# Two-layer transformer with differential attention, retention, dense and mixture-of-experts feed-forward

A Trainium2 kernel in raw Bass, and a series of changes to it. Each change is traced through the code, then its result is given.

The kernel is hand-scheduled: each engine runs its own program, and counting semaphores order them. The sync engine streams weights into `raw`; the scalar engine rounds each unit into `wh`, the vector engine writes the remainder into `wl`, and the tensor engine forms each product with these weights from three matmuls in the eight banks of `ps`. Each layer's `mixers` projects in ten groups, rotates queries and keys with temporaries in `xs`, runs both attentions, then gates and projects the result. Layer 0 adds a dense feed-forward; layer 1 runs eight experts in a hardware loop, two per trip, plus up to three overflow passes, gathering tokens by selection matmuls and adding results back into `h`. On the vector engine `link` attaches a `dchain` increment to an instruction and waits for it.

## The inputs

The reference program's inputs, by name, type and shape:

~~~text
x: float32 [1, 256, 1024]
positions: int32 [1, 256]
attn_norm: float32 [2, 1024]
w_in: float32 [2, 1024, 5120]
da_q_norm: float32 [2, 64]
da_k_norm: float32 [2, 64]
lam_q1: float32 [2, 64]
lam_k1: float32 [2, 64]
lam_q2: float32 [2, 64]
lam_k2: float32 [2, 64]
da_subln: float32 [2, 128]
w_proj_da: float32 [2, 512, 1024]
w_proj_ret: float32 [2, 512, 1024]
w_out: float32 [2, 1024, 1024]
ffn_norm: float32 [2, 1024]
dense_w1: float32 [1, 1024, 2816]
dense_w3: float32 [1, 1024, 2816]
dense_w2: float32 [1, 2816, 1024]
w_router: float32 [1, 1024, 8]
moe_w1: float32 [1, 8, 1024, 2816]
moe_w3: float32 [1, 8, 1024, 2816]
moe_w2: float32 [1, 8, 2816, 1024]
~~~

## The kernel

This version passes the check below. Parts that the changes do not touch are left out, as marked.

~~~python
import math
from contextlib import ExitStack
import numpy as np
import concourse.bass as bass
from concourse import mybir
F32 = mybir.dt.float32
F32R = mybir.dt.float32r
I32 = mybir.dt.int32
U32 = mybir.dt.uint32
ALU = mybir.AluOpType
ACT = mybir.ActivationFunctionType
AX = mybir.AxisListType
P = 128
SEQ = 256
TT = SEQ // P
D = 1024
KC = D // P
DEPTH = 2
HEADS = 4
HD = 64
VD = 128
AW = HEADS * VD
IN_W = 5120
FF = 2816
FC = FF // P
E = 8
EPS = 1e-6
DA_SCALE = HD ** -0.5
DA_THETA, RET_THETA = 500000.0, 10000.0
DA_HALF, RET_HALF = HD // 8, HD // 2
NF = DA_HALF + RET_HALF
MASKED = -1.0e30
UNIT = 2048
RAW, SPLIT = 6, 3
SLICES = FF // 256
IN_GROUPS = IN_W // 512
MIX_UNITS = 2 * IN_GROUPS + 4 + 4
FFN_UNITS = 2 * SLICES + FC // 2
MIX_BASE = [0, MIX_UNITS + FFN_UNITS]
DENSE_BASE = MIX_UNITS
MOE_BASE = MIX_BASE[1] + MIX_UNITS
OVER_BASE = MOE_BASE + E * FFN_UNITS
AHEAD = 2
ZQK, ZV, ZR, ZRV, ZG = 0, 2048, 3072, 4096, 5120
SGA, SGB = 6144, 8192
QKT, RETT = 10240, 12288
RIN = 13312
MIX_WORDS = RIN + HEADS * 384
# ... lines 49 to 63 left out
def build(nc, x, positions, attn_norm, w_in, da_q_norm, da_k_norm, lam_q1, lam_k1, lam_q2, lam_k2,
# ... lines 65 to 67 left out
    with ctx:
        def sb(name, shape, dt=F32):
            return ctx.enter_context(nc.sbuf_tensor(name, shape, dt))
        def sem(name):
            return ctx.enter_context(nc.semaphore(name))
# ... lines 73 to 75 left out
        def over(name, words, dt=F32):
            t = nc.alloc_sbuf_tensor_at(name, [P, words], dt, offset=place[0])
            place[0] += 4 * words
            return t
# ... lines 80 to 153 left out
        ps = ctx.enter_context(nc.psum_tensor("ps", [P, 8, 512], F32))
# ... lines 155 to 173 left out
        in_evac = sem("in_evac")
        zqk_ready = sem("zqk_ready")
        zr_ready = sem("zr_ready")
        silu_ready = sem("silu_ready")
        zt_tr = sem("zt_tr")
        zt_cp = sem("zt_cp")
        ret_s = sem("ret_s")
        ret_w = sem("ret_w")
# ... lines 182 to 194 left out
        yt_lo = sem("yt_lo")
        proj_evac = sem("proj_evac")
        m_ready = sem("m_ready")
        mt_tr = sem("mt_tr")
# ... lines 199 to 225 left out
        sc_done = sem("sc_done")
        h_add = sem("h_add")
        stored = sem("stored")
        w_in_v = [w_in[l].rearrange("(c p) n -> p c n", p=P) for l in range(DEPTH)]
# ... lines 230 to 234 left out
        def mixer_unit(l, u):
            if u < 2 * IN_GROUPS:
                g, half = divmod(u, 2)
                return [w_in_v[l][:, half * 4 + 2 * a:half * 4 + 2 * a + 2, g * 512:(g + 1) * 512] for a in (0, 1)]
            u -= 2 * IN_GROUPS
            if u < 4:
                v = (pr_v if u < 2 else pd_v)[l]
                n = u % 2
                return [v[:, 2 * a:2 * a + 2, n * 512:(n + 1) * 512] for a in (0, 1)]
            n, half = divmod(u - 4, 2)
            return [wo_v[l][:, half * 4 + 2 * a:half * 4 + 2 * a + 2, n * 512:(n + 1) * 512] for a in (0, 1)]
        def ffn_unit(w1, w3, w2, slot, u):
            if u < 2 * SLICES:
                j, half = divmod(u, 2)
                to = raw[:, slot, :].rearrange("p (c w n) -> p c w n", c=4, w=2)
                return [(to[:, :, a, :], w[:, half * 4:half * 4 + 4, j * 256:(j + 1) * 256])
                        for a, w in ((0, w1), (1, w3))]
            c = 2 * (u - 2 * SLICES)
            return [(raw[:, slot, a * D:(a + 1) * D], w2[:, c + a, :]) for a in (0, 1)]
        class Units:
            def __init__(self, base, i=None, per=0, raw_slots=RAW):
                self.base, self.i, self.per, self.raw_slots = base, i, per, raw_slots
                assert i is None or (per % raw_slots == 0 and per % SPLIT == 0)
            def at(self, const, per):
                return const if self.i is None else const + self.i * per
            def count(self, j):
                return self.at(self.base + j + 1, self.per)
            def before(self, j, n):
                c = self.base + j + 1 - n
                return None if self.i is None and c < 1 else self.at(c, self.per)
            def split_slot(self, j):
                return (self.base + j) % SPLIT
            def raw_slot(self, j):
                return (self.base + j) % self.raw_slots
            def landed(self, j):
                n, s = self.base + j, self.raw_slot(j)
                if self.raw_slots == RAW:
                    c = n // RAW + 1
                else:
                    c = len([m for m in range(OVER_BASE) if m % RAW == s])
                    c += len([m for m in range(OVER_BASE, n + 1) if m % SPLIT == s])
                return self.at(32 * c, 32 * (self.per // self.raw_slots))
        def load_unit(eng, U, j, pairs):
            v = U.before(j, U.raw_slots)
            if v is not None:
                eng.wait_ge(lo_ready, v)
            for to, of in pairs:
                eng.dma_start(to, of).then_inc(landed[U.raw_slot(j)], 16)
        def split_hi(act, U, j):
            act.wait_ge(landed[U.raw_slot(j)], U.landed(j))
            v = U.before(j, SPLIT)
            if v is not None:
                act.wait_ge(unit_used, v)
            nc.scalar.activation(wh[:, U.split_slot(j), :], raw[:, U.raw_slot(j), :], ACT.Copy).then_inc(hi_ready, 1)
        def split_lo(dve, U, j):
            dve.wait_ge(hi_ready, U.count(j))
            v = U.before(j, SPLIT)
            if v is not None:
                dve.wait_ge(unit_used, v)
            s = U.split_slot(j)
            nc.vector.tensor_tensor(wl[:, s, :], raw[:, U.raw_slot(j), :], wh[:, s, :].bitcast(F32),
                                    ALU.subtract).then_inc(lo_ready, 1)
        def product(o, xh, xl, bh, bl, start, stop):
            nc.tensor.matmul(o, xh, bh, start=start, stop=False)
            nc.tensor.matmul(o, xh, bl, start=False, stop=False)
            return nc.tensor.matmul(o, xl, bh, start=False, stop=stop)
        def gemm_unit(pe, U, j, outs, xT, chunks, start, stop):
            pe.wait_ge(lo_ready, U.count(j))
            s = U.split_slot(j)
            for a, c in enumerate(chunks):
                for o, cols in outs:
                    last = product(o, xT[0][:, c, cols], xT[1][:, c, cols],
                                   wh[:, s, a * 512:(a + 1) * 512], wl[:, s, a * 512:(a + 1) * 512],
                                   start and a == 0, stop and a == len(chunks) - 1)
            last.then_inc(unit_used, 1)
        tok = [slice(t * P, (t + 1) * P) for t in range(TT)]
# ... lines 311 to 313 left out
        def mx(off, words):
            return mix[:, off:off + words]
        block = ctx.enter_context(nc.Block())
        @block.sync
        def _(sp):
            sp.dma_start(h[:, :, :], x[0].rearrange("(t p) d -> p t d", p=P)).then_inc(x_in, 16)
            for l in range(DEPTH):
                U = Units(MIX_BASE[l])
# ... lines 322 to 324 left out
                if l == 0:
                    U = Units(DENSE_BASE)
                    for u in range(FFN_UNITS):
                        load_unit(sp, U, u, ffn_unit(*dn_v, U.raw_slot(u), u))
            with sp.Fori(0, E // 2) as i:
                U = Units(MOE_BASE, i, 2 * FFN_UNITS)
# ... lines 331 to 337 left out
            with sp.If(n_over > 0):
                with sp.Fori(0, n_over) as k:
                    e = sp.value_load(otab[0:1, bass.ds(k + 8, 1)], min_val=0, max_val=E - 1)
                    U = Units(OVER_BASE, k, FFN_UNITS, SPLIT)
                    w = [v[e] for v in me_v]
                    for u in range(FFN_UNITS):
                        load_unit(sp, U, u, ffn_unit(*w, U.raw_slot(u), u))
            sp.wait_ge(h_add, n_over * 4 + 4 * E)
            sp.dma_start(out[0].rearrange("(t p) d -> p t d", p=P), h[:, :, :]).then_inc(stored, 16)
            sp.wait_ge(stored, 16)
        @block.gpsimd
        def _(pool):
            nc.gpsimd.memset(nhalf[:, :], -0.5).then_inc(pool_const, 1)
            nc.gpsimd.memset(ones[:, :], 1.0).then_inc(pool_const, 1)
            pool.wait_ge(pool_const, 2)
            widths = [2, 32, 8, 4, 4, 2] * DEPTH
            for n, w in enumerate(widths):
                pool.wait_ge(ms_ready, n + 1)
                nc.gpsimd.tensor_tensor(rst[:, 0:w], ssq[:, 0:w], nhalf[:, 0:w], ALU.pow).then_inc(rs_ready, 1)
        @block.scalar
        def _(act):
# ... lines 359 to 381 left out
            nc.scalar.activation(lame[:, :, :], lams[:, :, :], ACT.Exp).then_inc(lam_exp, 1)
            nc.scalar.activation(wr_h[:, :, :], wr[:, :, :], ACT.Copy).then_inc(wr_hi, 1)
            split_to = [0]
            def split_until(U, j):
                while split_to[0] <= U.base + j:
                    split_hi(act, Units(0), split_to[0])
                    split_to[0] += 1
            def norm_stage(n, gain):
                if n == 0:
                    act.wait_ge(x_in, 16)
                else:
                    act.wait_ge(h_ready, n)
                for t in range(TT):
                    nc.scalar.activation(xs3[:, t, :], h[:, t, :], ACT.Square, accum_out=ssq[:, t:t + 1])\
                        .then_inc(sq_done, 1)
                for r in range(4):
                    act.wait_ge(xt_tr, 4 * n + r + 1)
                    for a in range(2):
                        c = 2 * r + a
                        ins = nc.scalar.activation(XT_h[:, c, :], ps[:, 4 + r, a * SEQ:(a + 1) * SEQ], ACT.Copy,
                                                   scale=gain[:, c:c + 1])
                    ins.then_inc(xt_hi, 1)
            def mixers(l):
                U = Units(MIX_BASE[l])
                split_until(U, AHEAD - 1)
                norm_stage(2 * l, g_attn[:, l, :])
                def evac(g):
                    act.wait_ge(unit_used, U.count(2 * g + 1))
                    acc = ps[:, 2 * (g % 2):2 * (g % 2) + 2, :]
                    if g < 2:
                        to = mx(ZQK, 2048).rearrange("p (t n) -> p t n", t=TT)[:, :, g * 512:(g + 1) * 512]
                    elif g < 6:
                        to = mx((ZV, ZR, ZRV, ZG)[g - 2], 1024).rearrange("p (t n) -> p t n", t=TT)
                    else:
                        a = (g - 6) % 2
                        to = mx((SGA, SGB)[(g - 6) // 2], 2048)\
                            .rearrange("p (t n) -> p t n", t=TT)[:, :, a * 512:(a + 1) * 512]
                    if g == 5:
                        nc.scalar.activation(mx(RIN, 1024).rearrange("p (t n) -> p t n", t=TT), acc, ACT.Sigmoid)
                    nc.scalar.activation(to, acc, ACT.Copy if g < 6 else ACT.Sigmoid).then_inc(in_evac, 1)
                qkT = mx(QKT, 2048).rearrange("p (r n) -> p r n", r=4)
                retT = mx(RETT, 1024).rearrange("p (r n) -> p r n", r=2)
                for g in range(IN_GROUPS):
                    if g > 0:
                        evac(g - 1)
                    if g == 9:
                        for r in range(6):
                            act.wait_ge(zt_tr, 6 * l + r + 1)
                            nc.scalar.activation(qkT[:, r] if r < 4 else retT[:, r - 4], ps[:, 4 + r % 4, :],
                                                 ACT.Copy).then_inc(zt_cp, 1)
                    split_until(U, 2 * g + 1 + AHEAD)
                evac(IN_GROUPS - 1)
                e0 = mx(ZR, 1024).rearrange("p (a n) -> p a n", a=8)
                e1 = mx(ZQK, 2048).rearrange("p (a n) -> p a n", a=8)
                s0 = ps[:, 0:2, :].rearrange("p b (h n) -> p (b h) n", h=4)
                s1 = ps[:, 2:6, :].rearrange("p b (h n) -> p (b h) n", h=2)
                for t, (e, s) in enumerate(((e0, s0), (e1, s1))):
                    act.wait_ge(nb_ready, 2 * l + t + 1)
                    for a in range(8):
                        ins = nc.scalar.activation(e[:, a], s[:, a], ACT.Exp, bias=nbs[:, t, a:a + 1],
                                                   scale=DA_SCALE, accum_out=sms[:, t, a:a + 1])
                        ins.then_inc(exp_done, 1)
                pdT = mx(QKT, 1536).rearrange("p (r n) -> p r n", r=3)
                for r in range(3):
                    act.wait_ge(pd_tr, 3 * l + r + 1)
                    nc.scalar.activation(pdT[:, r], ps[:, (0, 2, 3)[r], :], ACT.Copy).then_inc(pd_cp, 1)
                for t in range(TT):
                    act.wait_ge(da_o, 2 * l + t + 1)
                    if t == 0:
                        act.wait_ge(yr_ready, l + 1)
                    nc.scalar.activation(mx(RIN + 512 * t, 512), ps[:, (1, 4)[t], :], ACT.Square).then_inc(osq, 1)
                for r in range(4):
                    act.wait_ge(yt_tr, 4 * l + r + 1)
                    c, bank = ((4, 6), (6, 7), (0, 4), (2, 5))[r]
                    src = ps[:, bank, :].rearrange("p (a n) -> p a n", a=2)
                    nc.scalar.activation(XT_h[:, c:c + 2, :], src, ACT.Copy,
                                         scale=1.0 if r < 2 else g_subs[:, l:l + 1]).then_inc(yt_hi, 1)
                for u in range(4):
                    split_until(U, 2 * IN_GROUPS + u + AHEAD)
                for r in range(4):
                    act.wait_ge(mt_tr, 4 * l + r + 1)
                    nc.scalar.activation(XT_h[:, 2 * r:2 * r + 2, :],
                                         ps[:, 4 + r, :].rearrange("p (a n) -> p a n", a=2), ACT.Copy)\
                        .then_inc(mt_hi, 1)
                split_until(U, MIX_UNITS - 1)
            def sigmoid_slice(products, bank, buf):
                act.wait_ge(unit_used, products)
                nc.scalar.activation(buf, bank, ACT.Sigmoid).then_inc(sig_done, 1)
            def dense():
                split_until(Units(DENSE_BASE), AHEAD - 1)
                norm_stage(1, g_ffn[:, 0, :])
                def sigm(j):
                    b = 2 * (j % 2)
                    sigmoid_slice(Units(DENSE_BASE).count(2 * j + 1), ps[:, b:b + 2, 0:256],
                                  sgm[:, (j % 2) * 512:(j % 2 + 1) * 512].rearrange("p (t n) -> p t n", t=TT))
                def hi(j):
                    act.wait_ge(g_tr, j + 1)
                    nc.scalar.activation(gT3[0][:, 2 * j:2 * j + 2, :],
                                         ps[:, 4 + j % 2, :].rearrange("p (a n) -> p a n", a=2), ACT.Copy)\
                        .then_inc(g_hi, 1)
                for j in range(SLICES):
# ... lines 483 to 499 left out
            act.wait_ge(hn_full, 1)
            nc.scalar.activation(hn_h[:, :], xs[:, :], ACT.Copy).then_inc(hn_hi, 1)
            act.wait_ge(te_in, 1)
            nc.scalar.activation(te[:, :], tdf[:, :], ACT.Exp).then_inc(te_out, 1)
            def gather_hi(p, b):
                act.wait_ge(st_tr, p + 1)
                nc.scalar.activation(selT[:, b * SEQ:(b + 1) * SEQ], ps[:, 4, 0:SEQ], ACT.Copy).then_inc(st_cp, 1)
                for r in range(2):
                    act.wait_ge(gat, p * 4 + r + 1)
                    nc.scalar.activation(XT_h[:, 4 * r:4 * r + 4, tok[b]],
                                         ps[:, 6 + r, :].rearrange("p (c n) -> p c n", c=4), ACT.Copy)\
                        .then_inc(gat_hi, 1)
            def sigm(U, j0, j):
                sigmoid_slice(U.count(j0 + 2 * j + 1), ps[:, j % 2, 0:256], moe_sgm[:, (j % 2) * 256:(j % 2 + 1) * 256])
            def hi(q, j):
                act.wait_ge(g_tr, q * SLICES + j + 1)
                nc.scalar.activation(moe_gT3[0][:, 2 * j:2 * j + 2, :],
                                     ps[:, 4 + j % 2, 0:256].rearrange("p (a n) -> p a n", a=2), ACT.Copy)\
                    .then_inc(g_hi, 1)
            def expert(p, b, U, j0, first, last_split, gather_next):
# ... lines 520 to 540 left out
                act.wait_ge(unit_used, U.count(j0 + FFN_UNITS - 1))
                nc.scalar.activation(xs3[:, b, :].rearrange("p (a n) -> p a n", a=2), ps[:, 2:4, :], ACT.Copy)\
                    .then_inc(y_cp, 1)
            with act.Fori(0, E // 2) as i:
                U = Units(MOE_BASE, i, 2 * FFN_UNITS)
# ... lines 546 to 553 left out
        def _(pe):
            pe.wait_ge(consts_in, 16 * NLOADS)
            def transpose(o, i):
                return nc.tensor.transpose(o, i, ident[:, :])
            def norm_stage(n):
                pe.wait_ge(xs_ready, n + 1)
                for r in range(4):
                    for a in range(2):
                        for t in range(TT):
                            c = 2 * r + a
                            last = transpose(ps[:, 4 + r, a * SEQ + t * P:a * SEQ + (t + 1) * P],
                                             xs3[:, t, c * P:(c + 1) * P])
                    last.then_inc(xt_tr, 1)
            def mixers(l):
                U = Units(MIX_BASE[l])
# ... lines 569 to 571 left out
                for g in range(IN_GROUPS):
# ... lines 573 to 580 left out
                    if g == 8:
                        pe.wait_ge(zqk_ready, l + 1)
                        for r in range(6):
                            if r == 4:
                                pe.wait_ge(zr_ready, l + 1)
                            if r >= 4:
                                pe.wait_ge(zt_cp, 6 * l + r - 3)
                            for a in range(2):
                                for t in range(TT):
                                    src = zqk[:, t, (2 * r + a) * P:(2 * r + a + 1) * P] if r < 4 else \
                                        zr[:, t, (2 * (r - 4) + a) * P:(2 * (r - 4) + a + 1) * P]
                                    last = transpose(ps[:, 4 + r % 4, (a * 2 + t) * P:(a * 2 + t + 1) * P], src)
                            last.then_inc(zt_tr, 1)
                qkT = mx(QKT, 2048).rearrange("p (b n) -> p b n", b=8)
                retT = mx(RETT, 1024).rearrange("p (b n) -> p b n", b=4)
                pe.wait_ge(zt_cp, 6 * l + 6)
                for hd in range(HEADS):
                    rows = slice((hd % 2) * HD, (hd % 2 + 1) * HD)
                    q, k = retT[rows, hd // 2], retT[rows, 2 + hd // 2]
                    nc.tensor.matmul(ps[:, 4 + hd, 0:SEQ], k[:, 0:P], q, start=True, stop=True)
                    nc.tensor.matmul(ps[:, 4 + hd, SEQ:SEQ + P], k[:, P:SEQ], q[:, P:SEQ], start=True, stop=True)\
                        .then_inc(ret_s, 1)
                for t in range(TT):
                    n = P * (t + 1)
                    if t == 0:
                        pe.wait_ge(in_evac, IN_GROUPS * l + 9)
                    else:
                        pe.wait_ge(in_evac, IN_GROUPS * l + 10)
                        pe.wait_ge(ret_w, 4 * l + 2)
                    for hd in range(HEADS):
                        for c in range(2):
                            rows = slice(c * HD, (c + 1) * HD)
                            if t == 0:
                                o = ps[:, c, hd * P:(hd + 1) * P]
                            else:
                                o = ps[:, 2 + 2 * c + hd // 2, (hd % 2) * SEQ:(hd % 2 + 1) * SEQ]
                            last = nc.tensor.matmul(o, qkT[rows, hd, tok[t]], qkT[rows, 4 + hd, 0:n],
                                                    start=True, stop=True)
                            if hd == HEADS - 1:
# ... lines 620 to 632 left out
                pd1 = mx(ZQK, 1024).rearrange("p (h n) -> p h n", h=4)
                pdT = mx(QKT, 1536).rearrange("p (b n) -> p b n", b=12)
                pe.wait_ge(pd_ready, 2 * l + 1)
                for hd in range(HEADS):
# ... lines 637 to 649 left out
                for hd in range(HEADS):
                    cols = slice(hd * VD, (hd + 1) * VD)
                    nc.tensor.matmul(ps[:, 4, cols], pdT[:, 4 + 2 * hd], va[:, 0, cols], start=True, stop=False)
                    last = nc.tensor.matmul(ps[:, 4, cols], pdT[:, 5 + 2 * hd], va[:, 1, cols],
                                            start=False, stop=True)
                last.then_inc(da_o, 1)
                yv = xs[:, :].rearrange("p (m t n) -> p m t n", m=2, t=TT)
                for r in range(4):
                    m = 1 if r < 2 else 0
                    if r % 2 == 0:
                        pe.wait_ge(yr_ready if m else ya_ready, l + 1)
                    for a in range(2):
                        for t in range(TT):
                            c = 2 * (r % 2) + a
                            last = transpose(ps[:, (6, 7, 4, 5)[r], (a * 2 + t) * P:(a * 2 + t + 1) * P],
                                             yv[:, m, t, c * P:(c + 1) * P])
                    last.then_inc(yt_tr, 1)
                for u in range(4):
                    if u == 0:
                        pe.wait_ge(yt_lo, 4 * l + 2)
                    if u == 2:
                        pe.wait_ge(yt_lo, 4 * l + 4)
                    if u >= 2:
                        pe.wait_ge(proj_evac, 2 * l + u - 1)
                    outs = [(ps[:, 2 * (u % 2) + t, :], tok[t]) for t in range(TT)]
                    c0 = 4 if u < 2 else 0
                    gemm_unit(pe, U, 2 * IN_GROUPS + u, outs, (XT_h, XT_l), range(c0, c0 + 4), True, True)
                pe.wait_ge(m_ready, l + 1)
                mg = mx(SGA, 2048).rearrange("p (t n) -> p t n", t=TT)
                for r in range(4):
                    for a in range(2):
                        for t in range(TT):
                            c = 2 * r + a
                            last = transpose(ps[:, 4 + r, (a * 2 + t) * P:(a * 2 + t + 1) * P],
                                             mg[:, t, c * P:(c + 1) * P])
                    last.then_inc(mt_tr, 1)
                pe.wait_ge(mt_lo, 4 * l + 4)
                for n in range(2):
                    outs = [(ps[:, 2 * n + t, :], tok[t]) for t in range(TT)]
                    for half in range(2):
                        gemm_unit(pe, U, 2 * IN_GROUPS + 4 + 2 * n + half, outs, (XT_h, XT_l),
                                         range(4 * half, 4 * half + 4), half == 0, half == 1)
            def dense():
                U = Units(DENSE_BASE)
                norm_stage(1)
                pe.wait_ge(xt_lo, 8)
                def g_transposes(j):
# ... lines 697 to 719 left out
            def down_unit(pe, U, j, outs, gT, u):
                pe.wait_ge(lo_ready, U.count(j))
                s = U.split_slot(j)
                for a in range(2):
                    for banks, cols in outs:
                        for n in range(2):
                            b = slice(a * D + n * 512, a * D + (n + 1) * 512)
                            last = product(ps[:, banks[n], :], gT[0][:, 2 * u + a, cols], gT[1][:, 2 * u + a, cols],
                                           wh[:, s, b], wl[:, s, b], u == 0 and a == 0, u == SLICES - 1 and a == 1)
                last.then_inc(unit_used, 1)
            mixers(0)
# ... lines 731 to 750 left out
            def gather(p, b):
                pe.wait_ge(sel_ready, p + 1)
                for t in range(TT):
                    last = transpose(ps[:, 4, tok[t]], sel_f[:, (2 * b + t) * P:(2 * b + t + 1) * P])
                last.then_inc(st_tr, 1)
                for r in range(4):
                    if r >= 2:
                        pe.wait_ge(gat_hi, p * 2 + r - 1)
                    hn = (hn_h, hn_l)[r // 2][:, :].rearrange("p (t n) -> p t n", t=TT)
                    for a in range(4):
                        c = 4 * (r % 2) + a
                        for t in range(TT):
                            last = nc.tensor.matmul(ps[:, 6 + r % 2, a * P:(a + 1) * P], hn[:, t, c * P:(c + 1) * P],
                                                    sel_r[:, (2 * b + t) * P:(2 * b + t + 1) * P],
                                                    start=t == 0, stop=t == TT - 1)
                    last.then_inc(gat, 1)
# ... lines 767 to 778 left out
            def scatter(p, b):
                pe.wait_ge(y_cp, p + 1)
                for r in range(4):
                    t, n = divmod(r, 2)
                    if r >= 2:
                        pe.wait_ge(h_add, p * 4 + r - 1)
                    nc.tensor.matmul(ps[:, 6 + r % 2, :], selT[:, b * SEQ + t * P:b * SEQ + (t + 1) * P],
                                     xs3[:, b, n * 512:(n + 1) * 512], start=True, stop=True).then_inc(sc_done, 1)
            def expert(p, b, U, j0, first, scatter_prev, gather_next, scatter_here):
                if first:
                    gather(p, b)
                pe.wait_ge(gat_lo, p * 2 + 2)
                for j in range(SLICES):
                    if j >= 2:
                        pe.wait_ge(g_ready, (p + 1) * SLICES + j - 1)
                    for half in range(2):
                        gemm_unit(pe, U, j0 + 2 * j + half, [(ps[:, j % 2, :], tok[b])], (XT_h, XT_l),
                                         range(4 * half, 4 * half + 4), half == 0, half == 1)
                    if j >= 1:
                        g_transposes(p, j - 1)
                    if j == 1 and scatter_prev:
                        scatter(p - 1, 1 - b)
                if gather_next:
                    pe.wait_ge(h_add, p * 4)
                    pe.wait_ge(g_lo, (p + 1) * SLICES + SLICES - 2)
                    gather(p + 1, 1 - b)
                for u in range(SLICES):
                    pe.wait_ge(g_lo, (p + 1) * SLICES + u + 1)
                    if u == 0:
                        pe.wait_ge(y_cp, p)
                    down_unit(pe, U, j0 + 2 * SLICES + u, [((2, 3), slice(0, P))], moe_gT3, u)
                    if u == 0:
                        g_transposes(p, SLICES - 1, gather_next)
                if scatter_here:
                    scatter(p, b)
                    pe.wait_ge(h_add, p * 4 + 4)
            with pe.Fori(0, E // 2) as i:
                U = Units(MOE_BASE, i, 2 * FFN_UNITS)
                expert(2 * i, 0, U, 0, True, False, True, False)
                expert(2 * i + 1, 1, U, FFN_UNITS, False, True, False, True)
            pe.wait_ge(table_ready, 1)
            n_over = pe.value_load(otab[0:1, 0:1], min_val=0, max_val=3)
            with pe.If(n_over > 0):
                with pe.Fori(0, n_over) as k:
                    expert(k + E, 0, Units(OVER_BASE, k, FFN_UNITS, SPLIT), 0, True, False, False, True)
        @block.vector
        def _(dve):
            chain = [0]
            def link(ins):
                chain[0] += 1
                ins.then_inc(dchain, 1)
                dve.wait_ge(dchain, chain[0])
# ... lines 831 to 833 left out
            def inverse_root(width, scale):
                ts(ssq[:, 0:width], ssq[:, 0:width], scale, EPS, ALU.mult, ALU.add).then_inc(ms_ready, 1)
                roots[0] += 1
                dve.wait_ge(rs_ready, roots[0])
# ... lines 838 to 847 left out
            for a, k in ((0, sin), (1, cos)):
                k, r = k[:, :, :], ang[:, a]
                if a:
                    link(ts(k, ang[:, 2], 1 / turn, 0.25, ALU.mult, ALU.add))
                    link(ts(k, k, magic, magic, ALU.add, ALU.subtract))
                else:
                    link(ts(k, ang[:, 2], 1 / turn, magic, ALU.mult, ALU.add))
                    link(ts(k, k, magic, None, ALU.subtract))
# ... lines 856 to 876 left out
            def split_until(U, j):
                while split_to[0] <= U.base + j:
                    split_lo(dve, Units(0), split_to[0])
                    split_to[0] += 1
# ... lines 881 to 893 left out
            def rotate(x1, x2, cs, sn, tmp):
                tt(tmp[0], x1, cs, ALU.mult)
                tt(tmp[1], x2, sn, ALU.mult)
                tt(tmp[2], x1, sn, ALU.mult)
                link(tt(tmp[3], x2, cs, ALU.mult))
                tt(x1, tmp[0], tmp[1], ALU.subtract)
                return tt(x2, tmp[2], tmp[3], ALU.add)
            def mixers(l):
                U = Units(MIX_BASE[l])
# ... lines 903 to 906 left out
                for g in range(IN_GROUPS):
                    if g == 3:
                        dve.wait_ge(in_evac, IN_GROUPS * l + 2)
                        dve.wait_ge(xt_tr, 8 * l + 4)
                        link(tt(xs[:, :], zq, zq, ALU.mult))
                        link(reduce(ssq[:, 0:32], xs[:, :].rearrange("p (g d) -> p g d", d=HD), AX.X, ALU.add))
                        inverse_root(32, 1.0 / HD)
                        link(tt(zq32, zq32, rst[:, 0:32].unsqueeze(2).to_broadcast([P, 32, HD]), ALU.mult))
                    if g == 4:
                        for t in range(TT):
                            for a in range(2):
                                v = zq.rearrange("p (t a g d) -> p t a g d", t=TT, a=2, d=HD)[:, t, a]
                                ins = tt(v, v, g_qk[:, l, a, :].unsqueeze(1).to_broadcast([P, 8, HD]), ALU.mult)
                        link(ins)
                    if g == 5:
                        v = zq.rearrange("p (t g d) -> p t g d", t=TT, d=HD)
                        shape = [P, TT, 16, DA_HALF]
                        tmp = [xs[:, a * 256:(a + 1) * 256].rearrange("p (t g d) -> p t g d", t=TT, d=DA_HALF)
                               for a in range(4)]
                        rotate(v[:, :, :, 0:DA_HALF], v[:, :, :, DA_HALF:2 * DA_HALF],
                               cos[:, :, 0:DA_HALF].unsqueeze(2).to_broadcast(shape),
                               sin[:, :, 0:DA_HALF].unsqueeze(2).to_broadcast(shape), tmp).then_inc(zqk_ready, 1)
                    if g == 6:
                        dve.wait_ge(zqk_ready, l + 1)
                        dve.wait_ge(in_evac, IN_GROUPS * l + 4)
                        v = mx(ZR, 1024).rearrange("p (t g d) -> p t g d", t=TT, d=HD)
                        shape = [P, TT, 8, RET_HALF]
                        tmp = [xs[:, a * 512:(a + 1) * 512].rearrange("p (t g d) -> p t g d", t=TT, d=RET_HALF)
                               for a in range(4)]
                        rotate(v[:, :, :, 0:RET_HALF], v[:, :, :, RET_HALF:HD],
                               cos[:, :, DA_HALF:NF].unsqueeze(2).to_broadcast(shape),
                               sin[:, :, DA_HALF:NF].unsqueeze(2).to_broadcast(shape), tmp).then_inc(zr_ready, 1)
                    if g == 8:
                        dve.wait_ge(in_evac, IN_GROUPS * l + 6)
                        link(tt(mx(ZG, 1024), mx(ZG, 1024), mx(RIN, 1024), ALU.mult))
                    split_until(U, 2 * g + 1 + AHEAD)
                rin = mx(RIN, HEADS * 384).rearrange("p (h n) -> p h n", h=HEADS)
                for hd in range(HEADS):
                    dve.wait_ge(ret_s, 4 * l + hd + 1)
                    tt(rin[:, hd, 0:SEQ], ps[:, 4 + hd, 0:SEQ], decay[:, hd, :], ALU.mult)
                    tt(rin[:, hd, SEQ:384], ps[:, 4 + hd, SEQ:384], decay[:, hd, 0:P], ALU.mult).then_inc(ret_w, 1)
                s0 = ps[:, 0:2, :].rearrange("p b (h n) -> p (b h) n", h=4)
                s1 = ps[:, 2:6, :].rearrange("p b (h n) -> p (b h) n", h=2)
                mask8 = mask[:, :].unsqueeze(1).to_broadcast([P, 8, P])
                for t, (s, diag) in enumerate(((s0, s0), (s1, s1[:, :, P:SEQ]))):
                    dve.wait_ge(da_s, 4 * l + 2 * t + 2)
                    link(tt(diag, diag, mask8, ALU.add))
# ... lines 954 to 972 left out
                    link(ts(rcs[:, t, 4:8], rcs[:, t, 4:8], lamn[:, l:l + 1], None, ALU.mult))
                    link(tt(e, e, rcs[:, t, :].unsqueeze(2).to_broadcast([P, 8, n]), ALU.mult))
                    tt(e[:, 0:4], e[:, 0:4], e[:, 4:8], ALU.add).then_inc(pd_ready, 1)
                for t in range(TT):
                    dve.wait_ge(osq, 2 * l + t + 1)
                    o = ps[:, (1, 4)[t], :].rearrange("p (h n) -> p h n", h=HEADS)
                    link(reduce(ssq[:, 0:4], mx(RIN + 512 * t, 512).rearrange("p (h n) -> p h n", h=HEADS),
                                AX.X, ALU.add))
                    inverse_root(4, 1.0 / VD)
                    ins = tt(ya[:, t], o, rst[:, 0:4].unsqueeze(2).to_broadcast([P, HEADS, VD]), ALU.mult)
                ins.then_inc(ya_ready, 1)
                for r in range(4):
                    dve.wait_ge(yt_hi, 4 * l + r + 1)
                    c, bank = ((4, 6), (6, 7), (0, 4), (2, 5))[r]
                    v = ps[:, bank, :].rearrange("p (a n) -> p a n", a=2)
                    stt(XT_l[:, c:c + 2, :], v, 1.0 if r < 2 else g_subs[:, l:l + 1],
                        XT_h[:, c:c + 2, :].bitcast(F32), ALU.mult, ALU.subtract).then_inc(yt_lo, 1)
                for u in range(4):
                    n = u % 2
                    gate = mx(SGB if u < 2 else SGA, 2048)
                    gate = gate.rearrange("p (t n) -> p t n", t=TT)[:, :, n * 512:(n + 1) * 512]
                    split_until(U, 2 * IN_GROUPS + u + AHEAD)
                    dve.wait_ge(unit_used, U.count(2 * IN_GROUPS + u))
                    ins = tt(gate, gate, ps[:, 2 * n:2 * n + 2, :], ALU.mult)
                    if u < 2:
                        ins.then_inc(proj_evac, 1)
                    else:
                        link(ins)
                        if u == 2:
                            dve.wait_ge(proj_evac, 2 * l + 2)
                        other = mx(SGB, 2048).rearrange("p (t n) -> p t n", t=TT)[:, :, n * 512:(n + 1) * 512]
                        ins = tt(gate, gate, other, ALU.add)
                        if u == 3:
                            ins.then_inc(m_ready, 1)
                for r in range(4):
                    dve.wait_ge(mt_hi, 4 * l + r + 1)
                    v = ps[:, 4 + r, :].rearrange("p (a n) -> p a n", a=2)
                    tt(XT_l[:, 2 * r:2 * r + 2, :], v, XT_h[:, 2 * r:2 * r + 2, :].bitcast(F32), ALU.subtract)\
                        .then_inc(mt_lo, 1)
                split_until(U, MIX_UNITS - 1)
                for n in range(2):
                    dve.wait_ge(unit_used, U.count(2 * IN_GROUPS + 4 + 2 * n + 1))
                    v = h[:, :, n * 512:(n + 1) * 512]
                    ins = tt(v, ps[:, 2 * n:2 * n + 2, :], v, ALU.add)
                ins.then_inc(h_ready, 1)
            def dense():
                U = Units(DENSE_BASE)
                split_until(U, AHEAD - 1)
                norm_stage(1, g_ffn[:, 0, :])
                def g(j):
                    dve.wait_ge(sig_done, j + 1)
                    b = 2 * (j % 2)
                    cols = slice((j % 2) * 512, (j % 2 + 1) * 512)
                    s = sgm[:, cols].rearrange("p (t n) -> p t n", t=TT)
                    o = gbuf[:, cols].rearrange("p (t n) -> p t n", t=TT)
                    tt(o, ps[:, b:b + 2, 0:256], s, ALU.mult).then_inc(g_half, 1)
                    dve.wait_ge(g_half, j + 1)
                    tt(o, ps[:, b:b + 2, 256:512], o, ALU.mult).then_inc(g_ready, 1)
                def lo(j):
                    dve.wait_ge(g_hi, j + 1)
                    tt(gT3[1][:, 2 * j:2 * j + 2, :], ps[:, 4 + j % 2, :].rearrange("p (a n) -> p a n", a=2),
                       gT3[0][:, 2 * j:2 * j + 2, :].bitcast(F32), ALU.subtract).then_inc(g_lo, 1)
# ... lines 1035 to 1092 left out
            def select(b, e, places):
                for t in range(TT):
                    r = places[:, t, bass.ds(e, 1)]
                    cols = slice((2 * b + t) * P, (2 * b + t + 1) * P)
                    ts(sel_f[:, cols], iota[:, :], r, None, ALU.is_equal)
                    ins = ts(sel_r[:, cols], iota[:, :], r, None, ALU.is_equal)
                ins.then_inc(sel_ready, 1)
            def gather_lo(p, b):
                for r in range(2):
                    dve.wait_ge(gat, p * 4 + 2 + r + 1)
                    copy(XT_l[:, 4 * r:4 * r + 4, tok[b]], ps[:, 6 + r, :].rearrange("p (c n) -> p c n", c=4))\
                        .then_inc(gat_lo, 1)
            def g(p, U, j0, j):
                dve.wait_ge(sig_done, (p + 1) * SLICES + j + 1)
                cols = slice((j % 2) * 256, (j % 2 + 1) * 256)
                tt(moe_gbuf[:, cols], ps[:, j % 2, 0:256], moe_sgm[:, cols], ALU.mult).then_inc(g_half, 1)
                dve.wait_ge(g_half, (p + 1) * SLICES + j + 1)
                tt(moe_gbuf[:, cols], ps[:, j % 2, 256:512], moe_gbuf[:, cols], ALU.mult).then_inc(g_ready, 1)
            def lo(p, j):
                dve.wait_ge(g_hi, (p + 1) * SLICES + j + 1)
                tt(moe_gT3[1][:, 2 * j:2 * j + 2, :], ps[:, 4 + j % 2, 0:256].rearrange("p (a n) -> p a n", a=2),
                   moe_gT3[0][:, 2 * j:2 * j + 2, :].bitcast(F32), ALU.subtract).then_inc(g_lo, 1)
            def add_back(p, e, r):
                t, n = divmod(r, 2)
                dve.wait_ge(sc_done, p * 4 + r + 1)
                v = h[:, t, n * 512:(n + 1) * 512]
                stt(v, ps[:, 6 + r % 2, :], comb[:, t, bass.ds(e, 1)], v, ALU.mult, ALU.add).then_inc(h_add, 1)
            def expert(p, b, U, j0, e, places, first, last_split, scatter_prev, e_next, scatter_here):
                if first:
                    select(b, e, places)
# ... lines 1123 to 1125 left out
                for j in range(SLICES):
                    if j >= 1:
                        g(p, U, j0, j - 1)
                    if j >= 2:
                        lo(p, j - 2)
                    if j in (2, 3) and scatter_prev is not None:
                        for r in (0, 1) if j == 2 else (2, 3):
                            add_back(p - 1, scatter_prev, r)
                    if j == 7 and e_next is not None:
                        select(1 - b, e_next, places)
                    for a in range(2):
# ... lines 1137 to 1150 left out
            with dve.Fori(0, E // 2) as i:
                U = Units(MOE_BASE, i, 2 * FFN_UNITS)
# ... lines 1153 to 1161 left out
NLOADS = 12 + 6 * DEPTH
def lambda_init(layer):
    return 0.8 - 0.6 * math.exp(-0.3 * layer)
INPUTS = ["x", "positions", "attn_norm", "w_in", "da_q_norm", "da_k_norm", "lam_q1", "lam_k1", "lam_q2",
          "lam_k2", "da_subln", "w_proj_da", "w_proj_ret", "w_out", "ffn_norm", "dense_w1", "dense_w3",
          "dense_w2", "w_router", "moe_w1", "moe_w3", "moe_w2"]
def kernel(**inputs):
# ... lines 1169 to 1173 left out
    for name, a in tensors:
        arrays[f"in_{name}"] = a
        args.append(nc.dram_tensor(f"in_{name}", a.shape, mybir.dt.from_np(a.dtype), kind="ExternalInput").ap())
    args.append(nc.dram_tensor("out", (1, SEQ, D), F32, kind="ExternalOutput").ap())
# ... lines 1178 to 1181 left out
~~~

## The check

Each version is built for the chip and then run in the instruction-level simulator with its race detector on. The run must end, and the outputs must be finite and agree with the reference within bounds. A version can fail by a data race (a PSUM bank conflict among them), a semaphore race, a deadlock, NaN or inf, wrong values, a read of memory that it has not written, or a refusal by the build. The simulator fills memory that was never written with NaN and refuses most reads of bytes that still belong to an earlier tile.

## Change 1, to the kernel above

~~~diff
--- before.py
+++ after.py
@@ -799,12 +799,13 @@
                     if j == 1 and scatter_prev:
                         scatter(p - 1, 1 - b)
                 if gather_next:
-                    pe.wait_ge(h_add, p * 4)
+                    if scatter_prev:
+                        pe.wait_ge(h_add, p * 4)
                     pe.wait_ge(g_lo, (p + 1) * SLICES + SLICES - 2)
                     gather(p + 1, 1 - b)
                 for u in range(SLICES):
                     pe.wait_ge(g_lo, (p + 1) * SLICES + u + 1)
-                    if u == 0:
+                    if u == 0 and scatter_prev:
                         pe.wait_ge(y_cp, p)
                     down_unit(pe, U, j0 + 2 * SLICES + u, [((2, 3), slice(0, P))], moe_gT3, u)
                     if u == 0:
@@ -927,7 +928,6 @@
                                cos[:, :, 0:DA_HALF].unsqueeze(2).to_broadcast(shape),
                                sin[:, :, 0:DA_HALF].unsqueeze(2).to_broadcast(shape), tmp).then_inc(zqk_ready, 1)
                     if g == 6:
-                        dve.wait_ge(zqk_ready, l + 1)
                         dve.wait_ge(in_evac, IN_GROUPS * l + 4)
                         v = mx(ZR, 1024).rearrange("p (t g d) -> p t g d", t=TT, d=HD)
                         shape = [P, TT, 8, RET_HALF]
~~~

The change limits the `h_add` and `y_cp` waits in the tensor engine's `expert` to calls with `scatter_prev`, and removes the vector engine's `zqk_ready` wait at `g == 6`. Two things are to be checked: whether calls without `scatter_prev` have earlier waits implying those counts, and whether the second `rotate` writes its temporaries in `xs` only after the first has finished reading its own.

On the tensor engine only `expert(2 * i, 0, U, 0, True, False, True, False)` has `gather_next`, and its `scatter_prev` is false, so the `h_add` wait of 8i disappears. The odd call before it, p = 2i - 1, ends with `scatter(p, b)`, which waits `y_cp` at 2i, and then with `pe.wait_ge(h_add, p * 4 + 4)`, which is 8i. Overflow calls follow a call with the same ending. Both counts are implied.

At `g == 5` the temporaries are 256 columns wide, so `tt(x1, tmp[0], tmp[1], ALU.subtract)` reads `xs` columns 0 to 511. The only `link` in `rotate` precedes it; `zqk_ready` rises with the add after it. At `g == 6` `tmp[0]` is 512 wide and is written first, over those columns.

Between them stand `in_evac`, raised by the scalar engine for group 3, and the `hi_ready` and `unit_used` waits of `split_lo`, for work that does not depend on the subtract. No wait covers that read. The Trainium skill's VectorE page says one intervening op clears the same-engine read-after-write staleness it measured; it does not say this of a write after a read, and the detector demands a semaphore.

Verdict: it fails with a data race.

Result: the version failed with a data race.

~~~text
RaceCondition: Single-core race (core 0)
WRITE(xs) without proper synchronization with prior op READ(xs) which is DVE instruction #60, but this WRITE is only synchronized with DVE instructions through #59.
Prior Instruction I-7640 : DVE TensorTensor wait:S[dchain]>=21 out=[dt.float32@mix_set:[[14848, 128], [64, 32], [1, 8]]] in=[dt.float32@xs_set:[[2048, 128], [1, 256]], dt.float32@xs_set+256:[[2048, 128], [1, 256]]] op=AluOpType.subtract 
Current Instruction I-7649 : DVE TensorTensor wait:S[in_evac]>=4 out=[dt.float32@xs_set:[[2048, 128], [1, 512]]] in=[dt.float32@mix_set+3072:[[14848, 128], [64, 16], [1, 32]], dt.float32@cos_set+8:[[80, 128], [40, 2], [0, 8], [1, 32]]] op=AluOpType.mult 
~~~

## Change 2, to the kernel above

~~~diff
--- before.py
+++ after.py
@@ -993,17 +993,14 @@
                     gate = gate.rearrange("p (t n) -> p t n", t=TT)[:, :, n * 512:(n + 1) * 512]
                     split_until(U, 2 * IN_GROUPS + u + AHEAD)
                     dve.wait_ge(unit_used, U.count(2 * IN_GROUPS + u))
-                    ins = tt(gate, gate, ps[:, 2 * n:2 * n + 2, :], ALU.mult)
-                    if u < 2:
-                        ins.then_inc(proj_evac, 1)
-                    else:
-                        link(ins)
-                        if u == 2:
-                            dve.wait_ge(proj_evac, 2 * l + 2)
+                    link(tt(gate, gate, ps[:, 2 * n:2 * n + 2, :], ALU.mult))
+                    if u >= 2:
                         other = mx(SGB, 2048).rearrange("p (t n) -> p t n", t=TT)[:, :, n * 512:(n + 1) * 512]
                         ins = tt(gate, gate, other, ALU.add)
                         if u == 3:
                             ins.then_inc(m_ready, 1)
+                    else:
+                        dve.nop().then_inc(proj_evac, 1)
                 for r in range(4):
                     dve.wait_ge(mt_hi, 4 * l + r + 1)
                     v = ps[:, 4 + r, :].rearrange("p (a n) -> p a n", a=2)
~~~

The change links the gate multiply for every `u`, raises `proj_evac` from a `dve.nop()` when `u < 2`, and drops the vector engine's own `proj_evac` wait. Two things are to be checked: whether `proj_evac` rises only after the multiply has finished reading its `ps` banks, and whether the add at `u >= 2` reads `SGB` only after the products written there are complete.

`link` puts `then_inc(dchain, 1)` on the multiply and then issues `dve.wait_ge(dchain, chain[0])`. The `dve.nop()` follows that wait in the same program. The Trainium skill's PSUM page warns that a nop's own increment waits only for dispatch of earlier instructions; here the sequencer must first pass `dchain`, which the multiply raises on completion. `proj_evac` therefore reaches 2l + 1 and 2l + 2 after the reads of banks 0 and 1, then 2 and 3. The tensor engine asks for `2 * l + u - 1`: 2l + 1 before `u == 2` rewrites banks 0 and 1, 2l + 2 before `u == 3` rewrites banks 2 and 3. Its units at `u < 2` need no `proj_evac`, so no circle forms.

At `u < 2` `gate` is half n of `SGB`, and both products have passed their `dchain` wait before anything of `u == 2` is issued. The add reads `other` from those two halves, and its own `SGA` product is linked too. The dropped wait for 2l + 2 held nothing further back.

Verdict: it passes the check.

Result: the version passed the check.

## Change 3, to the kernel above

~~~diff
--- before.py
+++ after.py
@@ -799,12 +799,13 @@
                     if j == 1 and scatter_prev:
                         scatter(p - 1, 1 - b)
                 if gather_next:
-                    pe.wait_ge(h_add, p * 4)
+                    if scatter_prev:
+                        pe.wait_ge(h_add, p * 4)
                     pe.wait_ge(g_lo, (p + 1) * SLICES + SLICES - 2)
                     gather(p + 1, 1 - b)
                 for u in range(SLICES):
                     pe.wait_ge(g_lo, (p + 1) * SLICES + u + 1)
-                    if u == 0:
+                    if u == 0 and scatter_prev:
                         pe.wait_ge(y_cp, p)
                     down_unit(pe, U, j0 + 2 * SLICES + u, [((2, 3), slice(0, P))], moe_gT3, u)
                     if u == 0:
~~~

The change makes the tensor engine's `h_add` wait before the next `gather`, and its `y_cp` wait before the first `down_unit`, conditional on `scatter_prev`. Two things are to be checked: whether `gather` finds banks 6 and 7 already read by every earlier `add_back`, and whether `down_unit` finds banks 2 and 3 already copied out when `scatter_prev` is false.

`gather` writes banks `6 + r % 2`, and `add_back` reads them, raising `h_add` four times per call. `gather_next` is true only in the even call `expert(2 * i, 0, U, 0, True, False, True, False)`, where `scatter_prev` is false, so its wait for 4p = 8i is gone. The preceding odd call, p = 2i - 1, ends with `pe.wait_ge(h_add, p * 4 + 4)`, which is also 8i. In the even call neither `scatter` is issued, so no new `add_back` can be pending when `gather(p + 1, 1 - b)` starts. For i = 0 the count was zero.

`down_unit` writes banks 2 and 3; the scalar engine copies `ps[:, 2:4, :]` into `xs3` and raises `y_cp` once per call, so call p needs a count of p. An even call needs zero at i = 0 and otherwise follows `scatter(2i - 1, 1)`, whose first line waits `y_cp` at 2i. The first overflow call, p = 8, follows `scatter(7, 1)`, which waits for 8, and each later one follows an overflow call that has `scatter_here`. Banks 2 and 3 are copied out in every case, and the odd calls keep their wait.

Verdict: it passes the check.

Result: the version passed the check.

## Change 4, to the kernel above

~~~diff
--- before.py
+++ after.py
@@ -804,7 +804,7 @@
                     gather(p + 1, 1 - b)
                 for u in range(SLICES):
                     pe.wait_ge(g_lo, (p + 1) * SLICES + u + 1)
-                    if u == 0:
+                    if u == 0 and scatter_prev:
                         pe.wait_ge(y_cp, p)
                     down_unit(pe, U, j0 + 2 * SLICES + u, [((2, 3), slice(0, P))], moe_gT3, u)
                     if u == 0:
~~~

The change makes the tensor engine's `y_cp` wait before the first `down_unit` of `expert` conditional on `scatter_prev`. Two things are to be checked: whether every call without `scatter_prev` follows a wait that already implies `y_cp` at `p`, and whether calls with `scatter_prev` still order the copy of banks 2 and 3 into `xs3` before `down_unit` overwrites them.

Two call forms have `scatter_prev` false: `expert(2 * i, 0, U, 0, True, False, True, False)` and the overflow call with p = k + E. The call before an even one is p = 2i - 1 with `scatter_here`, and `scatter` opens with `pe.wait_ge(y_cp, p + 1)`, which is 2i. Before the overflow call k = 0, `scatter(7, 1)` waits for 8 = E; before a later k, `scatter` of call E + k - 1 waits for E + k. For i = 0 the dropped wait asked for zero. `y_cp` only rises, so each of these waits on the same queue already gives a count of p.

The odd call `expert(2 * i + 1, 1, U, FFN_UNITS, False, True, False, True)` has `scatter_prev` true. It still issues `pe.wait_ge(y_cp, p)` at `u == 0`, before `down_unit` writes banks `(2, 3)`. The scalar engine raises `y_cp` on its copy of `ps[:, 2:4, :]` into `xs3[:, b, :]`, so a count of p means call p - 1 has left those banks. Every overwrite stays behind its copy.

Verdict: it passes the check.

Result: the version passed the check.
